# A change to a kernel

A Trainium2 kernel in raw Bass. Each change is traced through the code before it is run; then its result is given, and at the end why.

## The inputs

From the reference program:

~~~python
D_MODEL = 1024
BATCH = 1
SEQ = 256
DEPTH = 2
GRID_W = 64
CTX_LEN = 256
N_MIXERS = 3
Q_BLOCK = 128
ROPE_THETA = 10000.0
NORM_EPS = 1e-6
N_MOD = 6
MLA_HEADS = 8
MLA_Q_LORA = 512
MLA_KV_LORA = 256
MLA_NOPE = 128
MLA_ROPE = 64
MLA_V = 128
CONV_WIDTH = 3
CONV_DIM = D_MODEL
GQA_HEADS = 16
GQA_KV_HEADS = 8
GQA_HEAD_DIM = 128
MOE_GROUPS = 4
MOE_EXPERTS_PER_GROUP = 8
MOE_EXPERTS = MOE_GROUPS * MOE_EXPERTS_PER_GROUP
MOE_TOP_K = 2
MOE_FF = 512
MOE_BLOCK = 128
N_A_LAYERS = DEPTH // 2
N_B_LAYERS = DEPTH - N_A_LAYERS
RMS_EPS = 1e-6
GATED_NORM_EPS = 1e-5
SSM_EXPAND = 2
SSM_D_INNER = SSM_EXPAND * D_MODEL
SSM_HEAD_DIM = 64
SSM_N_HEADS = SSM_D_INNER // SSM_HEAD_DIM
SSM_N_GROUPS = 8
SSM_D_STATE = 128
SSM_CONV = 4
SSM_CHUNK = 128
SSM_CONV_DIM = SSM_D_INNER + 2 * SSM_N_GROUPS * SSM_D_STATE
SSM_IN_DIM = SSM_D_INNER + SSM_CONV_DIM + SSM_N_HEADS
ATT_PATTERNS = ((128, 1), (512, 4), (2048, 16))
ATT_N_GROUPS = len(ATT_PATTERNS)
ATT_HEAD_DIM = 128
def setup_inputs(seed=0):
    out = dict(first_inputs(seed))
    for name, value in second_inputs(seed + 1).items():
        if name != "x":
            out[name + "_2"] = value
    return out
def setup_inputs(seed=0):
    import zlib
    import numpy as np
    out = dict(_drawn_inputs(seed))
    spreads = {}
    factors = {'mla_g_q': 8.0,
     'mla_g_kv': 5.9,
     'a_norm_2': 3.796,
     'ssm_conv_b_2': 4.102,
     'ssm_d_2': 53.328,
     'ssm_norm_2': 5.718,
     'kv_norm_2': 8.0,
     'b_norm_2': 8.0,
     'ffn_norm_2': 5.367}
    for name, (base, spread) in spreads.items():
        noise = np.random.default_rng([zlib.crc32(name.encode()), seed]).standard_normal(out[name].shape)
        drawn = base * np.exp(spread * noise) if base else spread * noise
        out[name] = __import__('jax').numpy.asarray(drawn.astype(out[name].dtype))
    for name, factor in factors.items():
        out[name] = (out[name] * factor).astype(out[name].dtype)
    return out
~~~

## The kernel

This version passes the check below. Parts that the changes do not touch are left out, as marked.

~~~python
import itertools
from contextlib import ExitStack
import numpy as np
import concourse.bass as bass
from concourse import mybir
from concourse.alu_op_type import AluOpType as ALU
F32 = mybir.dt.float32
F32R = mybir.dt.float32r
I32 = mybir.dt.int32
U32 = mybir.dt.uint32
ACT = mybir.ActivationFunctionType
AX = mybir.AxisListType
# ... lines 13 to 15 left out
RING = 6
# ... lines 17 to 23 left out
MLA_HEADS = 8
# ... lines 25 to 65 left out
    at, out = 0, {}
# ... lines 67 to 73 left out
    at, out = 0, {}
# ... lines 75 to 81 left out
class Signal:
    def __init__(self, sem, step=1):
        self.sem, self.step, self.n, self.values, self.known = sem, step, 0, {}, False
# ... lines 85 to 93 left out
    def at(self, *key):
        return self.sem, self.values[key] if self.known else 1
# ... lines 96 to 99 left out
class Gate:
    def __init__(self, engine):
        self.engine, self.passed = engine, {}
    def wait_ge(self, sem, value):
        if value > self.passed.get(sem, 0):
            self.passed[sem] = value
            self.engine.wait_ge(sem, value)
# ... lines 107 to 115 left out
class Arena:
    def __init__(self, tensor, size, rounded):
        self.tensor, self.size, self.at, self.rounded = tensor, size, 0, rounded
    def take_twins(self, *shape):
        at = self.at
        plain = self.take(*shape)
        self.at = at
# ... lines 123 to 125 left out
    def take(self, *shape, tensor=None):
        n = int(np.prod(shape))
        view = shaped((tensor or self.tensor)[:, self.at:self.at + n], shape)
        self.at += n
        assert self.at <= self.size, (self.at, self.size)
        return view
# ... lines 132 to 141 left out
class Banks:
    def __init__(self, psum, first):
        self.psum, self.first, self.table = psum, first, {}
        self.restart()
    def restart(self):
        self.turn, self.held, self.emptied = 0, set(), [self.first] * len(self.psum)
    def next(self, signal, *key):
        while self.turn in self.held:
            self.turn = (self.turn + 1) % len(self.psum)
        b, self.turn = self.turn, (self.turn + 1) % len(self.psum)
        (before, name), self.emptied[b], self.table[key] = self.emptied[b], (signal, key), b
# ... lines 153 to 159 left out
class Ring:
    def __init__(self, k):
        self.k = k
        self.slots, self.rounded = zip(*[k.twins(f"ring_{i}", [P, SLOT]) for i in range(RING)])
        self.landed = [k.counted(f"ring_landed_{i}", 16) for i in range(RING)]
# ... lines 165 to 170 stand in the diff
        for area in sorted(self.halves, key=lambda n: self.halves[n][1][1]):
# ... lines 172 to 175 left out
class Chunk:
    def __init__(self, k, name, *pieces, split=True):
        self.k, self.ring, self.name, self.pieces, self.split = k, k.ring, name, pieces, split
        self.size = max(first + int(np.prod(shape)) for shape, first, *_ in pieces)
# ... lines 180 to 185 stand in the diff
        w.wait_ge(*signal.at(*key))
        for n in range(2 if self.split else 1):
            self.before, ring.freed[ring.number % RING] = ring.freed[ring.number % RING], (self.k.pe, ("free", ring.number))
            ring.number += 1
        for shape, first, source, *part in self.pieces:
# ... lines 191 to 196 stand in the diff
        return [shaped(tensors[(self.number + n) % RING][:, first:first + int(np.prod(shape))], shape)
                for shape, first, *_ in self.pieces]
    def raw(self):
        return self.cut(self.ring.slots)
    def high(self):
        return self.cut(self.ring.rounded, 1)
    def low(self):
        return self.cut(self.ring.rounded)
    def round_scalar(self, e, w):
        ring, n = self.ring, self.size
# ... lines 207 to 209 left out
        e.activation(ring.rounded[(self.number + 1) % RING][:, 0:n].bitcast(F32R), ring.slots[self.number % RING][:, 0:n],
                     ACT.Copy).then_inc(*self.k.act.up("high", self.name))
    def rest_vector(self, e, w):
        ring, slot, n = self.ring, self.number % RING, self.size
        w.wait_ge(*self.k.act.at("high", self.name))
        e.tensor_tensor(ring.rounded[slot][:, 0:n].bitcast(F32R), ring.slots[slot][:, 0:n],
                        ring.rounded[(self.number + 1) % RING][:, 0:n], ALU.subtract
# ... lines 217 to 219 left out
class Half:
    def __init__(self, k, name, n_k, source):
        self.k, self.ring, self.name, self.n_k, self.source, self.number = k, k.ring, name, n_k, source, 0
        self.first = name[-1] * n_k
    def view(self):
        return self.ring.half_of(self.area).rearrange("p (k n) -> p k n", k=self.n_k)
    def fetch(self, e, w):
        ring = self.ring
        self.number, ring.half = ring.half, ring.half + 1
        self.area = self.number % (2 * RING)
        signal, key = ring.halves.get(self.area, ring.freed[self.area // 2])
        ring.halves[self.area] = (self.k.pe, ("half free", self.number))
        w.wait_ge(*signal.at(*key))
        e.dma_start(self.view(), self.source).then_inc(*ring.half_landed[self.area].up(self.name))
# ... lines 234 to 240 stand in the diff
                       for at in range(first, self.end)}
    def fetch(self, e, w, at):
        self.chunks[at].fetch(e, w)
    def step_tensor(self, e, w, at, turn=True):
        k, chunk = self.k, self.chunks[at]
        bank, emptied = k.banks.next(k.act, "mod row", self.layer, at)
        w.wait_ge(*emptied)
        w.wait_ge(*chunk.landed())
        (weights,) = chunk.raw()
        for i in range(KD):
            j = i % 4
            end = e.matmul(bank[32 * j:32 * j + 32, :], k.silu_cond[:, i, :], weights[:, i, :], start=i < 4, stop=i >= KD - 4)
        end.then_inc(*k.pe.up("mod row", self.layer, at))
        k.pe.mark("free", chunk.number)
        if turn and at > self.first:
            self.turn_tensor(e, w, at - 1)
    def turn_tensor(self, e, w, at):
        k = self.k
        bank, emptied = k.banks.next(k.dve, "mod part", self.layer, at)
        w.wait_ge(*emptied)
        w.wait_ge(*k.act.at("mod row", self.layer, at))
        for t in range(4):
            end = k.turn(e, bank[:, t * P:(t + 1) * P], self.row(at)[:, t * P:(t + 1) * P])
        end.then_inc(*k.pe.up("mod turn", self.layer, at))
    def close_tensor(self, e, w):
        self.turn_tensor(e, w, self.end - 1)
    def step_scalar(self, e, w, at):
        k = self.k
# ... lines 269 to 274 stand in the diff
        k, dve = self.k, self.k.dve
        parts = k.banks.of("mod part", self.layer, at)[:, :].rearrange("p (t j c) -> p t c j", t=4, j=4)[:, :, 0:2, :]
        w.wait_ge(*k.pe.at("mod turn", self.layer, at))
        e.tensor_reduce(k.mod[:, self.layer, 4 * at:4 * at + 4, :], parts, AX.X, ALU.add
                        ).then_inc(*dve.up("mod part", self.layer, at))
    def close_vector(self, e, w):
        k, dve = self.k, self.k.dve
        tiles = slice(4 * self.first, 4 * self.end)
        mod = k.mod[:, self.layer, :, :]
        w.wait_ge(*dve.now())
        e.tensor_tensor(mod[:, tiles, :], mod[:, tiles, :], along(k.col("b_mod")[:, self.layer, tiles], 2), ALU.add
                        ).then_inc(*dve.up("mod", self.layer, self.first))
        for which, (j, norm) in enumerate(((1, "norm_mix"), (4, "norm_ffn"))):
            if tiles.start <= j * KD and (j + 1) * KD <= tiles.stop:
                w.wait_ge(*dve.now())
                e.scalar_tensor_tensor(k.gain[:, self.layer, which, :, :], mod[:, j * KD:(j + 1) * KD, :], 1.0,
                                       along(k.col(norm)[:, self.layer, :], 2), ALU.add, ALU.mult
                                       ).then_inc(*dve.up("gain", self.layer, which))
class Squares:
    def __init__(self, k, name, T, buffers, per=1):
        self.k, self.name, self.T, self.buffers, self.per = k, name, T, buffers, per
    def square_scalar(self, e, w, n, value, ready):
        k = self.k
        w.wait_ge(*ready)
        if n >= 2:
            w.wait_ge(*k.pe.at("sum", self.name, n - 2))
# ... lines 301 to 306 left out
    def tile_tensor(self, e, w, n, final):
        k, buf = self.k, self.buffers[n % 2]
        w.wait_ge(*k.act.at("square", self.name, n))
        e.matmul(k.banks.of("mean", self.name)[:, 0:self.T], k.mat(f"ones_{D}"), buf, start=n == 0, stop=final
                 ).then_inc(*k.pe.up("sum", self.name, n))
        if final:
            k.pe.mark("sums", self.name)
            k.banks.drop("mean", self.name)
    def tokens_tensor(self, e, w, n, cols, final):
# ... lines 316 to 320 left out
        end.then_inc(*k.pe.up("sum", self.name, n))
        if final:
            k.pe.mark("sums", self.name)
    def close_tensor(self):
        self.k.banks.drop("mean", self.name)
class Kernel:
    def __init__(self, nc, ctx, a):
        self.nc, self.ctx, self.a = nc, ctx, a
        self.signals = []
        self.pe, self.act, self.dve, self.pool = (
            self.counted(n) for n in ("matmul_done", "scalar_done", "vector_done", "gpsimd_done"))
        self.constants = self.counted("constants_landed", 16)
        self.psum = [ctx.enter_context(nc.psum_tensor(f"bank_{i}", [P, BANK], F32)) for i in range(8)]
        self.banks = Banks(self.psum, (self.constants, ("constants",)))
        self.ring = Ring(self)
        self.layout, ncol = column_layout()
        self.row_at, nrow = row_layout()
        self.cols, self.rows = self.sb("cols", [P, ncol]), self.sb("rows", [P, nrow])
        self.mats = self.sb("mats", [P, len(MATS), P])
        self.X = self.sb("residual", [P, KD, SEQ + CTX])
        self.A, self.A_rounded = self.twins("normed", [P, KD, SEQ + CTX])
        self.rstd = self.sb("rstd", [P, SEQ + CTX])
        self.mod = self.sb("mod", [P, 2, N_MOD * KD, 2])
        self.gain = self.sb("gain", [P, 2, 2, KD, 2])
        self.silu_cond = self.sb("silu_cond", [P, KD, 32])
        self.arena_size = 17504
        self.arena_tensor, self.arena_rounded = self.twins("arena", [P, self.arena_size])
# ... lines 348 to 350 left out
    def sb(self, name, shape, dt=F32):
        return self.ctx.enter_context(self.nc.sbuf_tensor(name, shape, dt))
    def twins(self, name, shape):
        at = -(-self.nc.sbuf_base // 32) * 32
# ... lines 355 to 359 left out
        at, shape = self.layout[name]
        return shaped(self.cols[:, at:at + int(np.prod(shape))], shape)
    def row(self, name):
        at, n = self.row_at[name]
# ... lines 364 to 380 left out
    def turn(self, e, out, in_, rows=P):
# ... lines 382 to 394 left out
    def linear3_tensor(self, e, w, chunk, tag, first, n, values, n_k, T, empties, tiles=None, after=None):
        pe, (high,), (low,) = self.pe, chunk.high(), chunk.low()
        for t in range(n):
# ... lines 398 to 402 left out
            if t == n - 1:
                ends[1].then_inc(*pe.up("free", chunk.number + 1))
# ... lines 405 to 408 left out
    def mean_tensor(self, e, w, name, buf, n_k, T, width):
# ... lines 410 to 414 left out
        end.then_inc(*self.pe.up("sums", name))
    def mean_vector(self, e, w, name, T, eps):
        w.wait_ge(*self.pe.at("sums", name))
# ... lines 418 to 460 left out
    def modulated_parts_scalar(self, e, w, tag, layer, T, high):
        for k in range(KD):
            for c in range(T // SEQ):
                cols = slice(c * SEQ, (c + 1) * SEQ)
                w.wait_ge(*self.dve.at(tag, "value", k, c))
                e.activation(high(k)[:, cols].bitcast(F32R), self.A[:, k, cols], ACT.Identity,
                             bias=self.mod[:, layer, k, c:c + 1]).then_inc(*self.act.up(tag, "high", k, c))
            self.act.mark(tag, "high", k)
    def gated_vector(self, e, w, tag, m, T, layer, j):
        out = self.banks.of(tag, m)
        w.wait_ge(*self.pe.at(tag, m))
        for c in range(T // SEQ):
            cols = slice(c * SEQ, (c + 1) * SEQ)
            end = e.scalar_tensor_tensor(self.X[:, m, cols], out[:, cols], self.mod[:, layer, j * KD + m, c:c + 1],
# ... lines 475 to 481 left out
class Start:
    def __init__(self, k):
        self.k = k
# ... lines 485 to 507 left out
class Mla:
    def __init__(self, k):
        self.k, a, T = k, k.a, SEQ + CTX
        self.T, self.tables = T, k.counted("tables_landed", 16)
        ar = k.arena()
        self.CQ = ar.take(4, SEQ)
        ar.at = 0
        self.S = [ar.take(BANK) for _ in range(2)]
        self.CKV, self.KPE = ar.take(2, T), ar.take(2, T)
        (self.QN, self.O_high), self.QR = ar.take_twins(MLA_HEADS, SEQ), ar.take(MLA_HEADS // 2, SEQ)
        self.squared = ar.take(2, T)
        self.V, V_rounded = ar.take_twins(4, MLA_HEADS * P)
# ... lines 520 to 527 left out
        self.q_parts = [lambda i, x=x: x(i)[:, 0:SEQ] for x in self.x_parts]
        pt = self.PT.rearrange("p a b -> p (a b)")
# ... lines 530 to 535 stand in the diff
        pe_cols = wd[:, :, n_kv:n_kv + MLA_ROPE]
        self.w_dkv = Chunk(k, "w_dkv", ((KD, n_kv), 0, wd[:, :, 0:n_kv]),
# ... lines 538 to 542 left out
        for c in range(2):
            pieces, heads = [], slice(4 * c, 4 * c + 4)
# ... lines 545 to 549 left out
            self.w_uq.append(Chunk(k, ("w_uq", c), *pieces, split=False))
        wkv = a["mla_w_ukv"][0].rearrange("(k p) n -> p k n", p=P)
        self.w_ukv = Chunk(k, "w_ukv", ((2, 2 * MLA_HEADS * P), 0, wkv), split=False)
        self.w_o = [k.weights(("w_o", n), a["mla_w_o"][0], KD, n * 512, 512) for n in range(2)]
# ... lines 554 to 559 stand in the diff
        self.first.fetch(e, w, 3)
        self.w_dkv.fetch(e, w)
        self.rest.fetch(e, w, 4)
        self.rest.fetch(e, w, 5)
        for chunk in self.w_uq:
# ... lines 565 to 574 stand in the diff
        k.mean_tensor(e, w, "mla in", k.A, KD, T, D)
        for at in range(4):
            self.first.step_tensor(e, w, at)
        self.first.close_tensor(e, w)
        k.linear3_tensor(e, w, self.w_dq, "cq", 0, 4, self.q_parts, KD, SEQ, lambda m: dve, k.norm_tiles("mla x"))
        high, low = self.w_dkv.high(), self.w_dkv.low()
        for m in range(3):
            which, cols = (0, slice(m * P, (m + 1) * P)) if m < 2 else (1, slice(0, P))
            bank, emptied = banks.next(dve if m < 2 else act, "ckv", m)
            w.wait_ge(*emptied)
            ends = k.product3(e, w, bank[:, :], [lambda i, v=v: v[which][:, i, cols] for v in (high, low)], self.x_parts, KD,
                              self.w_dkv.ready())
            if m == 2:
                ends[1].then_inc(*pe.up("free", self.w_dkv.number + 1))
            ends[2].then_inc(*pe.up("ckv", m))
        pe.mark("free", self.w_dkv.number)
        k.mean_tensor(e, w, "cq", self.QN, 4, SEQ, 512)
        self.rest.step_tensor(e, w, 4)
        k.mean_tensor(e, w, "ckv", self.squared, 2, T, 256)
        self.rest.step_tensor(e, w, 5)
# ... lines 595 to 601 left out
        for c, chunk in enumerate(self.w_uq):
# ... lines 603 to 612 left out
            pe.mark("free", chunk.number)
        w.wait_ge(*dve.at("turned", (1, 5)))
        w.wait_ge(*act.at("uq", 1, 5))
        self.rest.step_tensor(e, w, 6)
        (weights,) = self.w_ukv.raw()
        w_heads = weights.rearrange("p k (h j c) -> p k h j c", j=2, c=P)
        w.wait_ge(*self.w_ukv.landed())
# ... lines 620 to 626 left out
        def scores(h):
# ... lines 628 to 631 left out
            if h == MLA_HEADS - 1:
                pe.mark("free", self.w_ukv.number)
# ... lines 634 to 641 left out
            for q, out in enumerate(outs):
# ... lines 643 to 648 stand in the diff
                w.wait_ge(*emptied)
                w.wait_ge(*dve.at("prob", h, q))
# ... lines 651 to 656 stand in the diff
            for i in range(4):
# ... lines 658 to 660 left out
        for h in range(MLA_HEADS):
            for q in range(2):
# ... lines 663 to 672 stand in the diff
        def sum_before(m):
# ... lines 674 to 679 left out
    def scalar(self, e, w):
        k, T = self.k, self.T
        pe, act, dve, banks = k.pe, k.act, k.dve, k.banks
        for at, n, view in ((0, SEQ, self.cos), (SEQ, SEQ, self.sin), (2 * SEQ, P, self.rot)):
# ... lines 684 to 688 left out
        for at in range(3):
            self.first.step_scalar(e, w, at)
        self.w_dq.round_scalar(e, w)
        self.first.step_scalar(e, w, 3)
        w.wait_ge(*dve.at("mod", 0, 0))
# ... lines 694 to 701 left out
        self.rest.step_scalar(e, w, 4)
# ... lines 703 to 705 left out
        self.rest.step_scalar(e, w, 5)
        w.wait_ge(*pe.at("sums", "cq"))
# ... lines 708 to 713 left out
        self.rest.step_scalar(e, w, 6)
# ... lines 715 to 726 left out
        def values(h):
            if h:
                w.wait_ge(*pe.at("o", h - 1))
            for q in range(2):
# ... lines 731 to 748 stand in the diff
        k.root_scalar(e, w, "mla out", SEQ)
        act.mark("end", "mla")
    def vector(self, e, w):
# ... lines 752 to 755 left out
        for at in range(3):
            self.first.step_vector(e, w, at)
        self.w_dq.rest_vector(e, w)
        self.first.step_vector(e, w, 3)
        self.first.close_vector(e, w)
        w.wait_ge(*dve.now())
        w.wait_ge(*pe.at("sums", "mla in"))
# ... lines 763 to 770 left out
        for buf, n_k, n, name, gain in ((self.CQ, 4, SEQ, "cq", "g_q"), (self.CKV, 2, T, "ckv", "g_kv")):
# ... lines 772 to 778 left out
            if name == "ckv":
                self.rest.step_vector(e, w, 4)
# ... lines 781 to 816 left out
        def values(h):
# ... lines 818 to 820 left out
            w.wait_ge(*dve.now())
# ... lines 822 to 842 stand in the diff
        k.mean_vector(e, w, "mla out", SEQ, NORM_EPS)
# ... lines 844 to 848 left out
class Moe:
    def __init__(self, k, layer, T, cap, before):
        self.k, self.layer, self.T, self.cap, self.before, a = k, layer, T, cap, before, k.a
# ... lines 852 to 858 left out
        ar = k.arena()
# ... lines 860 to 863 left out
        self.f = ar.take(NT, D)
# ... lines 865 to 874 stand in the diff
        self.eq4 = ar.take(NT, GROUPS)
# ... lines 876 to 890 left out
        for x in range(EXPERTS):
            for name, view, to in (("gate", self.gate, self.gates), ("up", self.up, self.ups)):
                to.append([Half(k, (name, layer, x, n), KD // 2, view[x][:, n, :, :]) for n in range(2)])
            self.downs.append([Half(k, ("down", layer, x, n), KF // 2, self.down[x][:, n * KF // 2:(n + 1) * KF // 2, :])
# ... lines 895 to 903 stand in the diff
                    half.fetch(e, w)
            for half in self.downs[x]:
                half.fetch(e, w)
        self.k.ring.close_halves()
# ... lines 908 to 917 left out
    def back_tensor(self, e, bank, x):
        for t in range(self.NT):
            end = self.k.turn(e, bank[:, t * P:(t + 1) * P], self.share[x][:, t, :])
        return end
    def turn_x_tensor(self, e, bank, x):
        rows = self.xe[x].rearrange("r (p j) -> r j p", j=KD // 2)
        for j in range(KD // 2):
            end = self.k.turn(e, bank[:, j * P:(j + 1) * P], rows[:, j, :])
        return end
    def turn_h_tensor(self, e, bank, x):
        cap = self.cap
        rows = self.h[x][0:cap, :].rearrange("r (p k) -> r k p", k=KF)
        for i in range(KF):
            end = self.k.turn(e, bank[:, i * cap:(i + 1) * cap], rows[:, i, :], cap)
        return end
    def gate_up_tensor(self, e, bank, x, n, gate, up):
        cap, ends = self.cap, [None, None]
        for j in range(KD // 2):
            for i, (weights, rows) in enumerate(((gate, slice(cap, 2 * cap)), (up, slice(0, cap)))):
# ... lines 937 to 949 left out
    def sum_tensor(self, e, x, last):
        cap = self.cap
        for i in range(KD // 2):
            for n in range(2):
                kk, rows = n * KD // 2 + i, slice(n * cap, (n + 1) * cap)
# ... lines 955 to 957 left out
    def tensor(self, e, w):
# ... lines 959 to 969 stand in the diff
        w.wait_ge(*self.router.at("router"))
# ... lines 971 to 976 left out
        for t in range(NT):
            for half in range(2):
                bank, emptied = banks.next(act, key, "row", t, half)
                w.wait_ge(*emptied)
# ... lines 981 to 987 stand in the diff
        for t in range(NT):
# ... lines 989 to 992 left out
        out = bank[:, NT * EXPERTS:(NT + 1) * EXPERTS]
# ... lines 994 to 1002 stand in the diff
            banks.hold(key, "acc", b)
# ... lines 1004 to 1021 left out
        def gate_up(x):
# ... lines 1023 to 1025 left out
            for n, (gate, up) in enumerate(zip(self.gates[x], self.ups[x])):
                w.wait_ge(*gate.landed())
                w.wait_ge(*up.landed())
                for half, end in zip((gate, up), self.gate_up_tensor(e, bank, x % 2, n, gate.view(), up.view())):
                    end.then_inc(*pe.up("half free", half.number))
# ... lines 1031 to 1036 left out
        def down(x):
# ... lines 1038 to 1040 left out
            for half in self.downs[x]:
                w.wait_ge(*half.landed())
                tiles = range(half.first, half.first + half.n_k)
                self.down_tensor(e, bank, x % 2, tiles, half.view()).then_inc(*pe.up("half free", half.number))
            pe.mark(key, "y", x)
        def add(x):
            w.wait_ge(*act.at(key, "y", x))
            w.wait_ge(*dve.at(key, "back", x))
            self.sum_tensor(e, x % 2, x == EXPERTS - 1).then_inc(*pe.up(key, "sum", x))
# ... lines 1050 to 1072 left out
    def scalar(self, e, w):
        k, layer, T, NT, cap, key = self.k, self.layer, self.T, self.NT, self.cap, self.key
        pe, act, dve, banks = k.pe, k.act, k.dve, k.banks
        k.meet(w, self.before)
        a = k.a
        e.dma_start(self.W[:, :, 0:GROUPS], a["moe_w_group"][layer].rearrange("(k p) n -> p k n", p=P)
# ... lines 1079 to 1094 stand in the diff
                e.activation(self.f[:, t, half * 512:(half + 1) * 512], banks.of(key, "row", t, half)[:, :], ACT.Copy
                             ).then_inc(*act.up(key, "row", t, half))
        act.mark(key, "f")
# ... lines 1098 to 1104 stand in the diff
                w.wait_ge(*pe.at(key, "xt", x - 2))
            e.activation(self.xe[x % 2], banks.of(key, "xe", x)[:, :], ACT.Copy).then_inc(*act.up(key, "xe", x))
# ... lines 1107 to 1118 left out
        def result(x):
            w.wait_ge(*pe.at(key, "y", x))
            if x >= 2:
                w.wait_ge(*pe.at(key, "sum", x - 2))
# ... lines 1123 to 1132 left out
        self.then.prepare_scalar(e, w)
# ... lines 1134 to 1137 left out
    def vector(self, e, w):
        k, layer, T, NT, cap, key = self.k, self.layer, self.T, self.NT, self.cap, self.key
# ... lines 1140 to 1143 left out
                                   ALU.mult, ALU.mult).then_inc(*dve.up(key, "value", i))
# ... lines 1145 to 1155 stand in the diff
                      ).then_inc(*dve.up(key, "logits"))
# ... lines 1157 to 1178 left out
        bias, total, hot, ep, e_sc, eq8 = k.row(f"route_bias_{layer}"), self.total, self.hot, self.ep, self.e_sc, self.eq8
# ... lines 1180 to 1182 left out
        first_max(self.gs, k.row("first_4"), GROUPS, self.eq4, self.g_hot)
# ... lines 1184 to 1192 left out
        first_max(e_sc, k.row("first_8"), PER_GROUP, eq8, hot[0])
# ... lines 1194 to 1198 left out
        first_max(e_sc, k.row("first_8"), PER_GROUP, eq8, hot[1])
# ... lines 1200 to 1211 left out
        by_token = self.table.rearrange("p x w t -> p w t x")
# ... lines 1213 to 1219 stand in the diff
        e.scalar_tensor_tensor(by_token[:, 0], bank[:, 0:NT * EXPERTS].rearrange("p (t x) -> p t x", t=NT), 1.0, self.both,
# ... lines 1221 to 1240 left out
        e.tensor_scalar(self.most, self.most, -float(cap), 0.0, ALU.add, ALU.max).then_inc(*dve.up())
# ... lines 1242 to 1250 stand in the diff
                w.wait_ge(*pe.at(key, "sum", x - 2))
# ... lines 1252 to 1263 left out
        for x in range(EXPERTS):
            if x + 2 < EXPERTS:
                places(x + 2)
            gated(x)
# ... lines 1268 to 1280 stand in the diff
    def out_vector(self, e, m):
        k, at = self.k, self.k.X[:, m, 0:self.T]
        return e.scalar_tensor_tensor(at, self.acc(m), k.mod[:, self.layer, 5 * KD + m, 0:1], at, ALU.mult, ALU.add)
# ... lines 1284 to 1299 left out
    def more_views(self):
        slots = self.k.ring.slots
# ... lines 1302 to 1421 left out
class Conv:
    def __init__(self, k, before):
        self.k, self.before, a = k, before, k.a
        ar = k.arena()
        self.C, self.V = ar.take(KD, SEQ), ar.take(2, SEQ + 2)
        (self.Z, self.Z_low), self.Z_high = ar.take_twins(KD, SEQ), ar.take_rounded(KD, SEQ)
        order = [part * D + half for half in (0, 512) for part in (1, 2, 0)]
        self.w_in = [k.weights(("conv in", n), a["conv_w_in"][0], KD, n, 512) for n in order]
        self.w_out = [k.weights(("conv out", n), a["conv_w_out"][0], KD, n * 512, 512) for n in range(2)]
        self.x_parts = k.parts_of_A()
        self.squares = Squares(k, "conv out", SEQ, [k.rstd[:, 0:SEQ], k.rstd[:, SEQ:]])
        self.tiles = [((first // P) // KD, (first // P) % KD) for first in order]
    def prepare_scalar(self, e, w):
        self.w_in[0].round_scalar(e, w)
    def prepare_vector(self, e, w):
        self.w_in[0].rest_vector(e, w)
# ... lines 1438 to 1444 left out
        for chunk, (part, first) in zip(self.w_in, self.tiles):
# ... lines 1446 to 1457 left out
    def scalar(self, e, w):
# ... lines 1459 to 1461 left out
        w.wait_ge(*dve.at("mod", 1, 0))
# ... lines 1463 to 1466 left out
        for n, (part, first) in enumerate(self.tiles):
# ... lines 1468 to 1496 left out
        for n, (part, first) in enumerate(self.tiles):
# ... lines 1498 to 1529 left out
class Between:
    def __init__(self, k, before):
        self.k, self.before = k, before
        ar = k.arena()
        self.squares = Squares(k, "between", SEQ, [ar.take(SEQ), ar.take(SEQ)])
# ... lines 1535 to 1561 left out
class Ssm:
    def __init__(self, k, before):
        self.k, self.before, a = k, before, k.a
        self.NC = NC = SEQ // CHUNK
        self.mask_landed = k.counted("ssm_mask_landed", 16)
        ar = k.arena()
# ... lines 1568 to 1578 left out
        cut = lambda n, size: work[:, n * size:(n + 1) * size]
# ... lines 1580 to 1593 left out
    def prepare_vector(self, e, w):
        self.w_z[0].rest_vector(e, w)
# ... lines 1596 to 1600 left out
    def tensor(self, e, w):
# ... lines 1602 to 1604 left out
        for n, chunk in enumerate(self.w_z):
            (high,), (low,) = chunk.high(), chunk.low()
            for c in range(NC):
# ... lines 1608 to 1611 left out
                if c == NC - 1:
                    ends[1].then_inc(*pe.up("free", chunk.number + 1))
# ... lines 1614 to 1623 left out
        ends[1].then_inc(*pe.up("free", self.w_dt.number + 1))
# ... lines 1625 to 1630 left out
        e.matmul(bank[:, 128:128 + HEADS], k.mat("ones"), self.adt[:, 0, :], start=True, stop=True
                 ).then_inc(*pe.up("ssm sums"))
        w.wait_ge(*act.at("ssm in"))
        w.wait_ge(*dve.at("ssm sums"))
# ... lines 1635 to 1697 left out
    def scalar(self, e, w):
# ... lines 1699 to 1736 left out
        e.activation(self.neg_a, k.row("a_log"), ACT.Exp).then_inc(*act.up("ssm a"))
        w.wait_ge(*dve.at("ssm sums"))
# ... lines 1739 to 1741 left out
        w.wait_ge(*pe.at("ssm sums"))
# ... lines 1743 to 1783 left out
    def sums(self):
        n = self.NC * SSM_G
        return self.t1.rearrange("p c h -> p (c h)")[:, 0:n].rearrange("p (c g) -> p c g", c=self.NC)
    def vector(self, e, w):
# ... lines 1788 to 1834 left out
        w.wait_ge(*pe.at("ssm sums"))
# ... lines 1836 to 1913 left out
    def gpsimd(self, e, w):
# ... lines 1915 to 1918 left out
        for c in range(NC):
            xs = self.XS[:, c, :].rearrange("p (h d) -> p h d", h=HEADS)
            w.wait_ge(*dve.at("xc", c))
            e.tensor_tensor(xs, xs, along(k.row("d_skip"), HEAD_P), ALU.mult).then_inc(*pool.up("skip", c))
# ... lines 1923 to 1932 left out
class Ffn:
    def __init__(self, k, layer, before):
        self.k, self.layer, self.before, self.key, a = k, layer, before, ("ffn", layer), k.a
        ar = k.arena()
        self.pad = FFN_CONV - 1
        (self.H, self.H_low), self.H_high = ar.take_twins(KFF, SEQ), ar.take_rounded(KFF, SEQ)
        self.PB, self.acc = ar.take(4, 2, SEQ + self.pad), ar.take(4, 2, SEQ)
        w_up = a["ffn_w_up_2"][layer].rearrange("(k p) (j n) -> p k j n", p=P, j=2)
        self.w_up = [Chunk(k, ("ffn up", layer, n), ((KD, 256), 0, w_up[:, :, 0, n * 256:(n + 1) * 256]),
                           ((KD, 256), KD * 256, w_up[:, :, 1, n * 256:(n + 1) * 256])) for n in range(KFF // 2)]
        w_down = a["ffn_w_down_2"][layer].rearrange("(k p) n -> p k n", p=P)
        self.down = [(0, KFF % 4)] + [(f, 4) for f in range(KFF % 4, KFF, 4)]
        self.w_down = [Chunk(k, ("ffn down", layer, n), ((n_k, D), 0, w_down[:, first:first + n_k, :]))
                       for n, (first, n_k) in enumerate(self.down)]
        self.x_parts = k.parts_of_A()
        self.squares = Squares(k, ("ffn out", layer), SEQ, [k.rstd[:, 0:SEQ], k.rstd[:, SEQ:]])
    def prepare_scalar(self, e, w):
        self.w_up[0].round_scalar(e, w)
    def prepare_vector(self, e, w):
        self.w_up[0].rest_vector(e, w)
# ... lines 1953 to 1955 left out
    def tensor(self, e, w):
# ... lines 1957 to 1959 left out
        for n, chunk in enumerate(self.w_up):
            parts = chunk.high(), chunk.low()
            for t in range(2):
# ... lines 1963 to 1968 left out
                if t == 1:
                    ends[1].then_inc(*pe.up("free", chunk.number + 1))
# ... lines 1971 to 1977 left out
        for n, (chunk, (first, n_k)) in enumerate(zip(self.w_down, self.down)):
            (high,), (low,), final = chunk.high(), chunk.low(), n + 1 == len(self.down)
            for m in range(KD):
# ... lines 1981 to 1984 left out
                if m == KD - 1:
                    ends[1].then_inc(*pe.up("free", chunk.number + 1))
                    ends[2].then_inc(*pe.up("free", chunk.number))
# ... lines 1988 to 2076 left out
class Dilated:
    def __init__(self, k, before):
        self.k, self.before, a, T = k, before, k.a, SEQ
        self.tables = k.counted("rotary_landed", 16)
        ar = k.arena()
# ... lines 2082 to 2113 left out
    def prepare_vector(self, e, w):
        self.w_kv[0].rest_vector(e, w)
# ... lines 2116 to 2124 left out
    def tensor(self, e, w):
# ... lines 2126 to 2136 left out
        def heads(n, last):
# ... lines 2138 to 2145 left out
            if last:
                ends[1].then_inc(*pe.up("free", chunk.number + 1))
# ... lines 2148 to 2152 left out
        def tokens(chunk, cols, dst_at):
            (high,), (low,), n = chunk.high(), chunk.low(), cols.stop - cols.start
            for c in range(2):
# ... lines 2156 to 2160 left out
                if c == 1:
                    ends[1].then_inc(*pe.up("free", chunk.number + 1))
# ... lines 2163 to 2345 left out
class Finish:
    def __init__(self, k, before):
        self.k, self.before = k, before
        self.stored = k.counted("result_stored", 16)
# ... lines 2350 to 2369 left out
def build(nc, a):
    with ExitStack() as ctx:
# ... lines 2372 to 2376 left out
        between = Between(k, ("moe", 1))
# ... lines 2378 to 2381 left out
        moe_0.then, moe_1.then, ssm.then, ffn_0.then, dilated.then, ffn_1.then = conv, ssm, ffn_0, dilated, ffn_1, None
# ... lines 2383 to 2488 left out
~~~

## The check

Each version is built for the chip and then run in the instruction-level simulator with its race detector on. The run must end, and the outputs must be finite and agree with the reference within bounds. A version can fail by a data race, a semaphore race, a deadlock, NaN or inf, wrong values, a read of memory that it has not written, or a refusal by the build. The simulator fills memory that was never written with NaN and refuses most reads of bytes that still belong to an earlier tile. The race detector takes semaphore waits and drains, with what follows from them, as order. Queue order serves between TensorE's matmuls and transposes, except in the row-tile case below; on another engine it does not order a compute instruction's write after an earlier compute instruction's read, whatever the distance. It also counts as data races, when nothing orders them, two engines on one PSUM bank and 32-partition quadrant, reads included; two matmuls from different row tiles of one tiling mode into one bank and quadrant; and two Pool instructions in which different Q7 cores both read or both write the same 16 partitions, the cores being counted from each operand's start partition. A wait on an engine's compute instruction covers its earlier compute instructions. Most reads of SBUF or PSUM bytes last written under another tensor's name are refused, padding included.

## Change 1, to the kernel above

~~~diff
--- before.py
+++ after.py
@@ -165,6 +165,7 @@
         self.half_landed = [k.counted(f"half_landed_{i}", 16) for i in range(2 * RING)]
         self.restart()
     def restart(self):
+        self.kept = set()
         self.number, self.half, self.freed = 0, 0, [(self.k.constants, ("constants",))] * RING
         self.halves = {}
     def close_halves(self):
@@ -180,6 +181,8 @@
         self.number = 0
     def fetch(self, e, w):
         ring = self.ring
+        while {(ring.number + n) % RING for n in range(2 if self.split else 1)} & ring.kept:
+            ring.number += 1
         self.number = ring.number
         slot = self.number % RING
         signal, key = ring.freed[slot]
@@ -191,6 +194,8 @@
             view = shaped(ring.slots[slot][:, first:first + int(np.prod(shape))], shape)
             e.dma_start(part[0](view) if part else view, source).then_inc(*ring.landed[slot].up())
         ring.landed[slot].mark(self.name)
+    def keep(self):
+        self.ring.kept.add(self.number % RING)
     def landed(self):
         return self.ring.landed[self.number % RING].at(self.name)
     def cut(self, tensors, n=0):
@@ -234,7 +239,8 @@
     def landed(self):
         return self.ring.half_landed[self.area].at(self.name)
 class Modulation:
-    def __init__(self, k, layer, first, steps, row):
+    def __init__(self, k, layer, first, steps, row, *busy):
+        self.busy = busy
         self.k, self.layer, self.first, self.end, self.row = k, layer, first, first + steps, row
         source = k.a["w_mod"][layer].rearrange("(k p) n -> p k n", p=P)
         self.chunks = {at: Chunk(k, ("w_mod", layer, at), ((KD, 512), 0, source[:, :, at * 512:(at + 1) * 512]), split=False)
@@ -269,6 +275,8 @@
         w.wait_ge(*k.pe.at("mod row", self.layer, at))
         if at - 2 >= self.first:
             w.wait_ge(*k.pe.at("mod turn", self.layer, at - 2))
+        elif self.busy:
+            w.wait_ge(*k.pe.at(*self.busy[at - self.first]))
         bank = k.banks.of("mod row", self.layer, at)
         e.activation(self.row(at), bank[:, :], ACT.Copy).then_inc(*k.act.up("mod row", self.layer, at))
     def step_vector(self, e, w, at):
@@ -530,6 +538,9 @@
         early, late = [pt[:, 0:512], pt[:, 512:1024]], [tables_both, k.rstd[:, :]]
         self.first = Modulation(k, 0, 0, 4, lambda at: early[at % 2])
         self.rest = Modulation(k, 0, 4, 8, lambda at: (early if at < 7 else late)[at % 2])
+        self.ahead = Modulation(k, 1, 0, 12, lambda at: late[at % 2], ("mod turn", 0, 10), ("mod turn", 0, 11))
+        between = [(self.rest, at) for at in range(7, 12)] + [(self.ahead, at) for at in range(12)]
+        self.between = [between[2 * h:2 * h + 2 if h < MLA_HEADS - 1 else None] for h in range(MLA_HEADS)]
         self.w_dq = k.weights("w_dq", a["mla_w_dq"][0], KD, 0, MLA_Q_LORA)
         wd = a["mla_w_dkv"][0].rearrange("(k p) n -> p k n", p=P)
         n_kv = MLA_KV_LORA
@@ -554,6 +565,7 @@
         self.squares = Squares(k, "mla out", SEQ, [tables_both[:, 0:SEQ], tables_both[:, SEQ:2 * SEQ]])
         self.turned = k.rstd[:, 0:SEQ]
     def sync(self, e, w):
+        k = self.k
         for at in range(3):
             self.first.fetch(e, w, at)
         self.w_dq.fetch(e, w)
@@ -565,10 +577,12 @@
             chunk.fetch(e, w)
         self.rest.fetch(e, w, 6)
         self.w_ukv.fetch(e, w)
-        for at in range(7, 12):
-            self.rest.fetch(e, w, at)
+        self.w_ukv.keep()
+        for modulation, at in sum(self.between, []):
+            modulation.fetch(e, w, at)
         for chunk in self.w_o:
             chunk.fetch(e, w)
+        k.ring.kept.clear()
     def tensor(self, e, w):
         k, T = self.k, self.T
         pe, act, dve, banks = k.pe, k.act, k.dve, k.banks
@@ -643,6 +657,11 @@
                 e.matmul(out[:, :], self.QN[:, h, q * P:(q + 1) * P], kn, start=True, stop=False)
                 e.matmul(out[:, :], self.QR[:, h // 2, q * P:(q + 1) * P], self.KPE[:, h % 2, :], start=False, stop=True
                          ).then_inc(*pe.up("scores", h, q))
+        def steps(h, which):
+            for modulation, at in self.between[h][which]:
+                modulation.step_tensor(e, w, at)
+                if modulation is self.rest and at == 11:
+                    modulation.close_tensor(e, w)
         def values(h):
             for q in range(2):
                 bank, emptied = banks.next(act, "pt", h, q)
@@ -651,6 +670,7 @@
                 for i in range(4):
                     end = k.turn(e, bank[:, i * P:(i + 1) * P], self.S[q][:, i * P:(i + 1) * P])
                 end.then_inc(*pe.up("pt", h, q))
+            steps(h, slice(1, None))
             bank, emptied = banks.next(dve, "o", h)
             w.wait_ge(*emptied)
             w.wait_ge(*act.at("pt", h, 1))
@@ -663,10 +683,9 @@
                 banks.drop("exp", h, q)
             if h + 1 < MLA_HEADS:
                 scores(h + 1)
-            if h < 5:
-                self.rest.step_tensor(e, w, 7 + h, turn=True)
+            steps(h, slice(0, 1))
             values(h)
-        self.rest.close_tensor(e, w)
+        self.ahead.close_tensor(e, w)
         self.squares.open_tensor(e, w)
         parts = (lambda i: self.O_high[:, i, :]), (lambda i: self.O_low[:, i, :])
         o_ready = lambda part, i: dve.at("o low" if part else "o high", i)
@@ -731,18 +750,21 @@
                 w.wait_ge(*pe.at("pt", h, q))
                 e.activation(self.PT[:, :, q * P:(q + 1) * P], banks.of("pt", h, q)[:, :].rearrange("p (k q) -> p k q", k=4),
                              ACT.Copy).then_inc(*act.up("pt", h, q))
+        def steps(h, which):
+            for modulation, at in self.between[h][which]:
+                modulation.step_scalar(e, w, at)
         w.wait_ge(*dve.at("turned", (1, 5)))
         w.wait_ge(*pe.at("rotated", (1, 5)))
         softmax(0)
         for h in range(MLA_HEADS):
-            if h < 5:
-                self.rest.step_scalar(e, w, 7 + h)
+            steps(h, slice(0, 1))
             if h == MLA_HEADS - 1:
                 self.w_o[0].round_scalar(e, w)
             values(h)
+            steps(h, slice(1, None))
             if h + 1 < MLA_HEADS:
                 softmax(h + 1)
-        w.wait_ge(*pe.at("mod turn", 0, 11))
+        w.wait_ge(*pe.at("mod turn", 1, 11))
         self.w_o[1].round_scalar(e, w)
         for m in range(KD):
             self.squares.square_scalar(e, w, m, k.X[:, m, 0:SEQ], dve.at("mla y", m))
@@ -822,21 +844,25 @@
             e.tensor_tensor(self.O_low[:, h, :].bitcast(F32R), out, self.O_high[:, h, :], ALU.subtract
                             ).then_inc(*dve.up("o low", h))
             dve.mark("o", h)
+        def sums(modulation, at):
+            modulation.step_vector(e, w, at)
+            if at == 11:
+                modulation.close_vector(e, w)
         self.rest.step_vector(e, w, 5)
         key_part(0)
         softmax(0)
         for h in range(MLA_HEADS):
             if h + 1 < MLA_HEADS:
                 key_part(h + 1)
-            if h < 5:
-                self.rest.step_vector(e, w, 6 + h)
+            for modulation, at in self.between[h - 1] if h else [(self.rest, 6)]:
+                sums(modulation, at)
             if h == MLA_HEADS - 1:
                 self.w_o[0].rest_vector(e, w)
             values(h)
             if h + 1 < MLA_HEADS:
                 softmax(h + 1)
-        self.rest.step_vector(e, w, 11)
-        self.rest.close_vector(e, w)
+        for modulation, at in self.between[-1]:
+            sums(modulation, at)
         self.w_o[1].rest_vector(e, w)
         for m in range(KD):
             k.gated_vector(e, w, "mla y", m, SEQ, 0, 2)
@@ -865,10 +891,6 @@
         self.weight = [ar.take(NT) for _ in range(2)]
         self.chosen = ar.take(2, NT * EXPERTS)
         self.W = ar.take(KD, GROUPS + EXPERTS)
-        self.ahead = None
-        if layer == 0:
-            mod_rows = [ar.take(512), ar.take(512)]
-            self.ahead = Modulation(k, 1, 0, 12, lambda at: mod_rows[at % 2])
         self.logits = ar.take(NT, GROUPS + EXPERTS)
         self.gs, self.g_hot = ar.take(NT, GROUPS), ar.take(NT, GROUPS)
         self.top, self.total, self.g_w = ar.take(NT), ar.take(NT), ar.take(NT)
@@ -895,9 +917,6 @@
                                for n in range(2)])
         self.key = ("moe", layer)
     def sync(self, e, w):
-        if self.ahead:
-            for at in range(12):
-                self.ahead.fetch(e, w, at)
         for x in range(EXPERTS):
             for pair in zip(self.gates[x], self.ups[x]):
                 for half in pair:
@@ -959,11 +978,6 @@
         k, layer, T, NT, key = self.k, self.layer, self.T, self.NT, self.key
         pe, act, dve, pool, banks = k.pe, k.act, k.dve, k.pool, k.banks
         k.meet(w, self.before)
-        def fill(first, n):
-            if self.ahead:
-                for at in range(first, first + n):
-                    self.ahead.step_tensor(e, w, at)
-        fill(0, 2)
         n_log = GROUPS + EXPERTS
         bank, emptied = banks.next(dve, key, "logits")
         w.wait_ge(*emptied)
@@ -981,7 +995,6 @@
                 for j in range(4):
                     end = k.turn(e, bank[:, j * P:(j + 1) * P], k.A[:, 4 * half + j, t * P:(t + 1) * P])
                 end.then_inc(*pe.up(key, "row", t, half))
-        fill(2, 5)
         bank, emptied = banks.next(dve, key, "ranks")
         w.wait_ge(*emptied)
         w.wait_ge(*dve.at(key, "both"))
@@ -994,9 +1007,6 @@
         for t in range(NT):
             end = e.matmul(out, k.mat("ones"), self.both[:, t, :], start=t == 0, stop=t == NT - 1)
         end.then_inc(*pe.up(key, "ranks"))
-        fill(7, 5)
-        if self.ahead:
-            self.ahead.close_tensor(e, w)
         w.wait_ge(*pool.at(key, "zero"))
         for b in range(KD // 2):
             _, emptied = banks.next(dve, key, "acc", b)
@@ -1079,16 +1089,11 @@
                     ).then_inc(*self.router.up())
         e.dma_start(self.W[:, :, GROUPS:], a["moe_w_expert"][layer].rearrange("(k p) n -> p k n", p=P)
                     ).then_inc(*self.router.up("router"))
-        def fill(first, n):
-            if self.ahead:
-                for at in range(first, first + n):
-                    self.ahead.step_scalar(e, w, at)
         w.wait_ge(*dve.at("mod", layer, 4 if layer == 0 else 0))
         for i in range(KD):
             w.wait_ge(*dve.at(key, "value", i))
             e.activation(k.A[:, i, 0:T], k.A[:, i, 0:T], ACT.Identity, bias=k.mod[:, layer, 3 * KD + i, 0:1]
                          ).then_inc(*act.up(key, "x", i))
-        fill(0, 2)
         for t in range(NT):
             for half in range(2):
                 w.wait_ge(*pe.at(key, "row", t, half))
@@ -1098,7 +1103,6 @@
         for name, x in (("g", self.logits[:, :, 0:GROUPS]), ("e", self.ep)):
             w.wait_ge(*dve.at(key, "shifted", name))
             e.activation(x, x, ACT.Exp).then_inc(*act.up(key, "exp", name))
-        fill(2, 10)
         def rows(x):
             w.wait_ge(*pe.at(key, "xe", x))
             if x >= 2:
@@ -1145,11 +1149,6 @@
         count = k.row("count")
         for n in range(2):
             e.tensor_scalar(self.slots[:, n * cap:(n + 1) * cap], count[:, 0:cap], 1.0, None, ALU.add).then_inc(*dve.up())
-        def fill(first, n):
-            if self.ahead:
-                for at in range(first, first + n):
-                    self.ahead.step_vector(e, w, at)
-        fill(0, 1)
         n_log = GROUPS + EXPERTS
         w.wait_ge(*pe.at(key, "logits"))
         e.tensor_copy(self.logits, banks.of(key, "logits")[:, 0:NT * n_log].rearrange("p (t n) -> p t n", n=n_log)
@@ -1213,7 +1212,6 @@
         for j, out in enumerate((self.tmp, by_token[:, 1])):
             tt(out, self.chosen[:, j, :].rearrange("p (t x) -> p t x", t=NT), along(self.weight[j], EXPERTS), ALU.mult)
         tt(by_token[:, 1], by_token[:, 1], self.tmp, ALU.add)
-        fill(1, 5)
         bank = banks.of(key, "ranks")
         w.wait_ge(*pe.at(key, "ranks"))
         w.wait_ge(*dve.now())
@@ -1242,9 +1240,6 @@
         w.wait_ge(*dve.now())
         e.tensor_copy(self.flag[:, :].bitcast(I32), self.most).then_inc(*dve.up(key, "flag"))
         places(1)
-        fill(6, 6)
-        if self.ahead:
-            self.ahead.close_vector(e, w)
         def turned_back(x):
             w.wait_ge(*pe.at(key, "back", x))
             if x >= 2:
@@ -1268,13 +1263,13 @@
             if x + 1 < EXPERTS:
                 turned_back(x + 1)
                 turned_x(x + 1)
-        self.then.prepare_vector(e, w)
         w.wait_ge(*pe.at(key, "sum", EXPERTS - 1))
         for m in range(KD):
             self.out_vector(e, m).then_inc(*dve.up(key, "out", m))
             if m % 2:
                 dve.mark(key, "acc", m // 2)
         self.more_vector(e)
+        self.then.prepare_vector(e, w)
         k.mean_vector(e, w, ("moe", layer), SEQ, NORM_EPS)
         k.root_vector(e, w, ("moe", layer), SEQ)
         dve.mark("end", key)
~~~

### Trace

**Step 1. Hunks in order.**
- Ring and `Chunk`: a `kept` set; `fetch` skips numbers whose slots are kept.
- `Modulation`: `busy` keys, waited on by the first ACT row copies.
- `Mla.__init__`: `self.ahead` (layer 1, 12 steps, rows in `late`) and the `between` schedule.
- `Mla.sync`: `w_ukv` kept, 17 fetches, `w_o`, then clear.
- `Mla.tensor`, `scalar`, `vector`: two or three steps per head.
- `Moe`: `mod_rows` (1024 floats of arena), the `ahead` fetches and every `fill` are removed; `prepare_vector` moves behind `more_vector`.

**Step 2. The schedule.** `between` has 5 + 12 = 17 entries. h=0: r7, r8. h=1: r9, r10. h=2: r11, a0. h=3: a1, a2. h=6: a7, a8. h=7 takes `14:None`: a9, a10, a11. PE, ACT and DVE walk the same list. DVE does r6 at h=0 and then `between[h - 1]`, with `between[-1]` after the loop. Every step occurs once per engine.

**Step 3. Ring slots.** Do the skips keep numbers and slots consistent? Numbers: first 0 to 2, `w_dq` 3 and 4, first 5, `w_dkv` 6 and 7, rest 8 and 9, `w_uq` 10 and 11, r6 12, `w_ukv` 13 (slot 1, kept). The 17 fetches take 14 to 18, 20 to 24, 26 to 30, 32, 33. Thus a4=24, a7=28, a8=29, a9=30, a10=32, a11=33. `w_o[0]` takes 34 and 35 (slots 4, 5). `w_o[1]` tries 36 {0,1} and 37 {1,2}, then takes 38 and 39 (slots 2, 3). `freed` is indexed by slot, so a skipped number leaves no dangling key: slot 4 waits for free 28, slot 2 for free 32. Both of these keys are marked by `k.pe.mark("free", chunk.number)`.

**Step 4. Can the fetch queue hang?** `w_o[0]` is rounded by ACT at h=7 before `values(7)`. Its raw slot needs a7, and its high slot needs a8, the `before` of slot 5. PE runs both in iteration 6. The earlier fetches a9, a10, a11 wait for 24, 26, 27 (a4, a5, a6), all older. `w_o[1]`, needing a10 and a11, is queued behind `w_o[0]` and is rounded only after the loop. No cycle arises. The first MoE half of area 0 waits for free 30; areas 2 and 3 wait for free 13, marked in `scores(7)`. Those keys exist.

**Step 5. Row buffers.** r10 lies in `late[0]` (`tables_both`), r11 in `late[1]` (`k.rstd`). a0 overwrites `late[0]`; `w.wait_ge(*k.pe.at(*self.busy[at - self.first]))` waits for turn (0, 10). a1 waits for turn (0, 11). From a2 on the `at - 2` wait serves. r8 now writes `tables_both` at h=0, one head earlier. Could the rotary tables still be in use? Before its loop ACT waits for `dve.at("turned", (1, 5))` and `pe.at("rotated", (1, 5))`, the last rotary items. After the loop the wait for turn (1, 11) also covers turn 10, as one PE instruction covers earlier ones, so the squares may overwrite `tables_both`. DVE has passed turn 11 in `sums` before `mean_vector` uses `rstd`.

**Step 6. PE against ACT.** At h=0 PE issues row 7 and turn 6, the probability turns, row 8 and turn 7, then o(0). ACT issues copy 7, the PT copies, copy 8. Turn 7 needs only copy 7. At h=2 PE issues row 11, turn 10, then turn 11 by `close_tensor`; turn 11 needs copy 11, which ACT does before `values(2)` and which needs turn 9 from h=1. At h=7, a11's `step_tensor` turns row 10, for which ACT must finish `values(7)`; that needs the pt turns, already issued, and o(6). Copy 11 needs turn 9, issued in step a10. `ahead.close_tensor` follows o(7) and supplies turn 11. This closes.

**Step 7. PSUM rotation.** More steps mean more banks per head; might PE wait for a bank that DVE empties too late? The allocations of `scores` are partly left out; the `drop("exp", h, q)` calls imply two held banks, and one key bank T is assumed. Then held T+1, T+2; row T+3; part T+4; pt T+5, T+6; row T+7; part T, emptied by `key_part(h + 1)`; o T+3, emptied by ACT. In the next head the key bank is T+4, whose part DVE summed before `values(h)`. A later part at T waits for the sum of the first part, which precedes the sum it feeds on DVE. At h=2 two parts come together (T+4, T+5), and the T+5 one meets the held outputs of `scores(4)`; DVE empties it right after `key_part(4)`, which needs only the key product. At h=7 nine allocations over eight free banks bring o back to row a9's bank. The count holds, subject to those unseen lines.

**Step 8. DVE order.** In iteration h DVE needs the turn of the second entry of h-1, issued by PE in the first step of h, before o(h), and PE before it needs only `key_part(h + 1)`. For h=3 the entries are r11, `close_vector`, a0; a0's turn is in step a1. `close_vector` for layer 1 touches `mod` and `gain` of layer 1 only, separate bytes from layer 0's reads. It starts with `w.wait_ge(*dve.now())`.

**Step 9. Removed MoE work.** Did any removed wait order something else? Layer 1 already ran every path with `self.ahead = None`, and layer 0 now has the same arena layout. Layer 0's tensor, scalar and vector bodies keep their `meet`, `logits`, `ranks`, `xe` and `back` waits. The consumers `dve.at("mod", 1, 0)` in `Conv` now meet an earlier increment under the same key. No printed reference to `moe.ahead` remains.

**Step 10. Moved `prepare_vector`.** `rest_vector` waits for ACT's `high`, then writes the low part of the next chunk. The `out` operations depend on `pe.at(key, "sum", EXPERTS - 1)` and no line there reads the low part. `mean_vector` waits for PE sums, fed by ACT squares, neither of which reads that chunk. The overflow block uses ring slots through `more_views`, whose slots are not printed. The conv chunk now sits at 40 and 41 (slots 4, 5) where it was at 35 and 36 (slots 5, 0). That is the residual unknown; nothing printed shows a clash.

**Step 11. Legality.** New operands are existing kinds: matmul into PSUM, ACT copy to SBUF, DVE reduce from one PSUM tensor. `late` views are 512 wide, and all four 32-partition strips are written before the copy.

**Step 12. Weighing.** No fault follows from the printed lines. The riskiest new access is a0's copy into `tables_both`, closed by the `busy` wait for turn (0, 10); next comes the bank rotation. The forecast is that the version will pass, with doubt left for the hidden overflow block and the allocations in `scores`.

Verdict before the run: it passes the check (chance of passing: 77 in 100).

### Result

The version passed the check. It also gave the right result on a Trainium2 chip.

## Why change 1 passed

A near version deadlocked:

~~~text
DeadlockException: Deadlock detected!
simulate(): machine quiescent with 64 timeline(s) still parked — deadlock:
  core 0 I-106: parked on SemWait { wait: SyncWait { sync_type: semaphore, id: 100, ant_name: Some("matmul_done"), wait_mode: sem_ge_imm, wait_value: Some(114), wait_reg: None }, receive_overhead_ns: 0 }
  core 0 I-14097: parked on SemWait { wait: SyncWait { sync_type: semaphore, id: 100, ant_name: Some("matmul_done"), wait_mode: sem_ge_imm, wait_value: Some(82), wait_reg: None }, receive_overhead_ns: 8 }
[cut]
~~~

From that version to this one:

~~~diff
--- before.py
+++ after.py
@@ -166,4 +166,5 @@
         self.restart()
     def restart(self):
+        self.kept = set()
         self.number, self.half, self.freed = 0, 0, [(self.k.constants, ("constants",))] * RING
         self.halves = {}
@@ -181,4 +182,6 @@
     def fetch(self, e, w):
         ring = self.ring
+        while {(ring.number + n) % RING for n in range(2 if self.split else 1)} & ring.kept:
+            ring.number += 1
         self.number = ring.number
         slot = self.number % RING
@@ -192,4 +195,6 @@
             e.dma_start(part[0](view) if part else view, source).then_inc(*ring.landed[slot].up())
         ring.landed[slot].mark(self.name)
+    def keep(self):
+        self.ring.kept.add(self.number % RING)
     def landed(self):
         return self.ring.landed[self.number % RING].at(self.name)
@@ -561,4 +566,5 @@
         self.turned = k.rstd[:, 0:SEQ]
     def sync(self, e, w):
+        k = self.k
         for at in range(3):
             self.first.fetch(e, w, at)
@@ -572,8 +578,10 @@
         self.rest.fetch(e, w, 6)
         self.w_ukv.fetch(e, w)
+        self.w_ukv.keep()
         for modulation, at in sum(self.between, []):
             modulation.fetch(e, w, at)
         for chunk in self.w_o:
             chunk.fetch(e, w)
+        k.ring.kept.clear()
     def tensor(self, e, w):
         k, T = self.k, self.T
~~~

The easiest place to break is the weight ring. `w_ukv` takes number 13, slot 1, and its slot is freed only by `pe.mark("free", self.w_ukv.number)` at `scores(7)`. The fetches r7 to r11 take 14 to 18, so the next number, 19, falls on slot 1.

In the near version a0 takes 19, and its fetch waits for free 13. PE calls `scores(7)` in iteration 6, but must first run a0's `step_tensor` in iteration 2, which stops at `w.wait_ge(*chunk.landed())`. The DMA waits for PE and PE waits for the DMA. Both parked waits shown are on `matmul_done`, at 114 and 82. Likely one is this fetch and the other an engine behind PE; the message gives only instruction numbers, no engine or line of the kernel, and the rest is cut.

Here `self.w_ukv.keep()` and the `while` in `fetch` move a0 to number 20, slot 2, which waits only for free 14, released by r7 in head 0. `k.ring.kept.clear()` returns slot 1 to later fetches.

The deciding rule comes from the code: fetches are issued in order, and each waits for its slot's last user, so no chunk fetched after `w_ukv` and needed before `scores(7)` may sit on slot 1. The pass was seen in the simulator and on the chip.

The trace in hindsight. Steps 3 and 4 decided it: their ring numbers recount correctly. Step 4 never names the cycle that the skip avoids, a0 on slot 1 waiting for free 13.

Step 8 is false in "PE before it needs only `key_part(h + 1)`": `step_tensor` also waits for an emptied bank and `chunk.landed()`, and `turn_tensor` for the ACT row copy. The landed wait is the one in the near version's cycle.

Step 6 is false in "Turn 7 needs only copy 7": `turn_tensor` also has `w.wait_ge(*emptied)`.

Step 7 guessed one key bank and two held outputs from left-out lines; step 10 rested on the unprinted slots of `more_views`. The pass shows that neither broke this version on the paths that the run took.

To carry over. When ring fetches are added between a long-lived chunk's fetch and its release, number them by slot and check that none needed before that release lands on the chunk's slot.
